# A change to a kernel

A Trainium2 kernel in Tile for eight cores. Each change is traced through the code before it is run; then its result is given, and at the end why.

## The inputs

From the reference program:

~~~python
D_MODEL = 1024
BATCH = 1
SEQ = 256
DEPTH = 2
RMS_EPS = 1e-6
ROPE_THETA = 500000.0
SSD_HEAD_DIM = 64
SSD_D_INNER = D_MODEL
SSD_HEADS = SSD_D_INNER // SSD_HEAD_DIM
SSD_GROUPS = 4
SSD_D_STATE = 128
SSD_CONV = 4
SSD_CHUNK = 256
SSD_CONV_DIM = SSD_D_INNER + 2 * SSD_GROUPS * SSD_D_STATE
DIL_PAIRS = ((128, 1), (512, 4), (2048, 16))
DIL_HEAD_DIM = 64
DIL_HEADS_PER_GROUP = 8
DIL_HEADS = DIL_HEADS_PER_GROUP * len(DIL_PAIRS)
DIL_QKV = DIL_HEADS * DIL_HEAD_DIM
DIL_OUT = DIL_HEADS_PER_GROUP * DIL_HEAD_DIM
MOBA_HEAD_DIM = 64
MOBA_WIDTH = D_MODEL
MOBA_HEADS = MOBA_WIDTH // MOBA_HEAD_DIM
MOBA_BLOCK = 256
MOBA_TOPK = 3
MOBA_Q_CHUNK = 16
EVEN_IN_SIZES = (SSD_D_INNER, SSD_CONV_DIM, SSD_HEADS, DIL_QKV, DIL_QKV, DIL_QKV, DIL_OUT)
EVEN_IN = sum(EVEN_IN_SIZES)
EVEN_MIX = SSD_D_INNER + DIL_OUT
ODD_IN = 4 * MOBA_WIDTH
N_EVEN = (DEPTH + 1) // 2
N_ODD = DEPTH // 2
kernel_name = "hybrid_ssd_dilated_moba_trunk"
~~~

The reference program's inputs, by name, type and shape, before any split over the cores:

~~~text
x: bfloat16 [1, 256, 1024]
even_norm_w: bfloat16 [1, 1024]
even_w_in: bfloat16 [1, 1024, 8208]
even_conv_w: bfloat16 [1, 2048, 4]
even_conv_b: bfloat16 [1, 2048]
even_dt_bias: bfloat16 [1, 16]
even_a_log: bfloat16 [1, 16]
even_d_skip: bfloat16 [1, 16]
even_ssd_norm_w: bfloat16 [1, 1024]
even_q_norm: bfloat16 [1, 64]
even_k_norm: bfloat16 [1, 64]
even_w_out: bfloat16 [1, 1536, 1024]
odd_norm_w: bfloat16 [1, 1024]
odd_w_in: bfloat16 [1, 1024, 4096]
odd_q_norm: bfloat16 [1, 64]
odd_k_norm: bfloat16 [1, 64]
odd_w_out: bfloat16 [1, 1024, 1024]
~~~

## The kernel

This version passes the check below.

~~~python
from contextlib import ExitStack
import ml_dtypes
import numpy as np
import concourse.bass as bass
from concourse import mybir
BF = mybir.dt.bfloat16
F32 = mybir.dt.float32
HF = mybir.dt.float16
ACT = mybir.ActivationFunctionType
ALU = mybir.AluOpType
AX = mybir.AxisListType
NEG = -1e30
EPS = 1e-6
def input_shard_spec():
    cores = ("core_a", "core_b", "hbm")
    return {
        "even_dt_bias": (None, cores),
        "even_a_log": (None, cores),
        "even_d_skip": (None, cores),
        "even_ssd_norm_w": (None, cores),
        "even_w_out": (None, None, cores),
        "odd_norm_w": (None, cores),
        "odd_w_out": (None, None, cores),
    }
def _tables():
    p = np.arange(128)[:, None]
    c = np.arange(128)[None, :]
    ident = (p == c).astype(np.float32)
    tri = (p <= c).astype(np.float32)
    ones = np.ones((128, 128), np.float32)
    strict = (p > c).astype(np.float32)
    mats = np.concatenate([ident, tri, ones, tri, strict], axis=1)
    d = p - c
    keep = [(d >= 0) & (d <= 63), (d >= 0) & (d <= 64), (d >= 1) & (d <= 64),
            (d >= 0) & (d % 2 == 0), (d >= 0) & (d % 8 == 0), d >= 0]
    masks = np.where(np.concatenate(keep, axis=1), 0.0, NEG).astype(np.float32)
    order = np.concatenate([2 * np.arange(128) + b for b in range(2)])
    inv = (500000.0 ** (-np.arange(8, dtype=np.float32) * 2.0 / 16)).astype(np.float32)
    rope = []
    for tok in (order, np.arange(256)):
        ang = tok.astype(np.float32)[:, None] * inv[None, :]
        co, si = np.cos(ang), np.sin(ang)
        cs = np.concatenate([co, co], axis=1).reshape(2, 128, 16)
        sn = np.concatenate([si, -si], axis=1).reshape(2, 128, 16)
        rope += [cs, sn]
    rope = np.stack(rope).transpose(2, 0, 1, 3).reshape(128, 128)
    return (
        mats.astype(np.float16),
        ident.astype(ml_dtypes.bfloat16),
        masks.astype(ml_dtypes.bfloat16),
        np.ascontiguousarray(rope.astype(np.float32)),
    )
def kernel(tc, ins, outs):
    nc = tc.nc
    mm = nc.tensor.matmul
    tp = nc.tensor.transpose
    V, S, G = nc.vector, nc.scalar, nc.gpsimd
    mats_np, identb_np, masks_np, rope_np = _tables()
    identb_d = nc.inline_tensor(identb_np, name="identb_tbl")
    mats_d = nc.inline_tensor(mats_np, name="mats_tbl")
    sel_np = np.zeros((8, 8), np.float32)
    for c in range(8):
        sel_np[c, c // 2 * 2:c // 2 * 2 + 2] = 1.0 / 256
    sel_d = nc.inline_tensor(sel_np, name="sel_tbl")
    masks_d = nc.inline_tensor(masks_np, name="masks_tbl")
    rope_d = nc.inline_tensor(rope_np, name="rope_tbl")
    groups = [list(range(8))]
    AG = "R p f -> S p R f"
    with ExitStack() as ctx:
        cp = ctx.enter_context(tc.sbuf_pool(name="cp", bufs=1))
        wk = ctx.enter_context(tc.sbuf_pool(name="wk", bufs=1))
        ps = ctx.enter_context(tc.tile_pool(name="ps", bufs=5, space=bass.MemoryType.PSUM))
        pacc = ctx.enter_context(tc.tile_pool(name="pacc", bufs=1, space=bass.MemoryType.PSUM))
        def bank(shape, dt=F32):
            return ps.tile(shape, dt, tag="ps", name="ps")
        ss_all = wk.tile([128, 8, 2], F32, name="ss_all")
        y_all = wk.tile([128, 8, 256], HF, name="y_all")
        o_all = wk.tile([64, 8, 256], HF, name="o_all")
        h1_all = [wk.tile([128, 8, 128], HF, name=f"h1_all{a}") for a in range(2)]
        ss1_all = wk.tile([128, 8, 2], F32, name="ss1_all")
        o1_all = [wk.tile([128, 8, 128], HF, name=f"o1_all{a}") for a in range(2)]
        fin_all = [wk.tile([128, 8, 128], BF, name=f"fin_all{a}") for a in range(2)]
        identb = cp.tile([128, 128], BF, name="identb")
        x_sb = wk.tile([128, 2, 1024], BF, name="x_sb")
        xr = ins["x"][0].rearrange("(a p) d -> p a d", p=128)
        mats = cp.tile([128, 640], HF, name="mats")
        rowA = cp.tile([1, 6], BF, name="rowA")
        rowQ = cp.tile([1, 4, 64], BF, name="rowQ")
        rowN = cp.tile([1, 2, 128], BF, name="rowN")
        cw = cp.tile([128, 3, 4], BF, name="cw")
        cb = cp.tile([1, 3, 128], BF, name="cb")
        nc.sync.dma_start(out=x_sb[:, 0, :], in_=xr[:, 0, :])
        nc.scalar.dma_start(out=identb[:], in_=identb_d[:, :])
        nc.scalar.dma_start(out=x_sb[:, 1, :], in_=xr[:, 1, :])
        S.preload_act_table_set("natural_log_exp_and_others")
        nc.scalar.dma_start(out=mats[:], in_=mats_d[:, :])
        ident = mats[:, 0:128]
        tri = mats[:, 128:256]
        T01 = mats[:, 128:384]
        ones = mats[:, 256:384]
        m01 = mats[:, 128:512]
        strict = mats[:, 512:640]
        pid = nc.sync.partition_id()
        par = pid // 2
        gpid = nc.gpsimd.partition_id()
        gpar = gpid // 2
        def load(eng, name, shape, src, dt=BF, pool=cp):
            t = pool.tile(shape, dt, name=name)
            eng.dma_start(out=t[:], in_=src)
            return t
        nw0 = load(G, "nw0", [128, 8], ins["even_norm_w"][0].rearrange("(p k) -> p k", k=8))
        cwr, cbr = ins["even_conv_w"][0], ins["even_conv_b"]
        G.dma_start(out=cw[:, 0, :], in_=cwr[bass.ds(gpid * 128, 128), :])
        G.dma_start(out=cw[:, 1:3, :], in_=cwr[1024:2048, :].rearrange("(j c) k -> c j k", j=2)[bass.ds(gpar * 128, 128), :, :])
        rope = load(G, "rope", [128, 4, 2, 16], rope_d[:, :].rearrange("p (a b c) -> p a b c", a=4, b=2), dt=F32)
        G.dma_start(out=cb[:, 0, :], in_=cbr[:, bass.ds(gpid * 128, 128)])
        G.dma_start(out=cb[:, 1:3, :], in_=cbr[:, 1024:2048].rearrange("o (j c) -> o j c", j=2)[:, :, bass.ds(gpar * 128, 128)])
        G.dma_start(out=rowN[:, 0, :], in_=ins["even_ssd_norm_w"][0:1, :])
        G.dma_start(out=rowN[:, 1, :], in_=ins["odd_norm_w"][0:1, :])
        for i, n in enumerate(("odd_q_norm", "odd_k_norm")):
            G.dma_start(out=rowQ[:, 2 + i, :], in_=ins[n][0:1, :])
        w0 = ins["even_w_in"][0]
        w0r = w0.rearrange("(p k) f -> p k f", k=8)
        w0h = w0[:, 3088:8208].rearrange("(p k) (j f) -> p k j f", k=8, f=512)
        wh = wk.tile([128, 8, 10, 64], BF, name="wh")
        wxbc = wk.tile([128, 3, 8, 128], BF, name="wxbc")
        wdt = wk.tile([128, 8, 2], BF, name="wdt")
        wz = wk.tile([128, 8, 128], BF, name="wz")
        def load_head(j):
            nc.sync.dma_start(out=wh[:, :, j, :], in_=w0h[:, :, j, bass.ds(pid * 64, 64)])
        nc.sync.dma_start(out=wdt[:], in_=w0r[:, :, bass.ds(pid * 2 + 3072, 2)])
        nc.sync.dma_start(out=wxbc[:, 0], in_=w0r[:, :, bass.ds(pid * 128 + 1024, 128)])
        nc.sync.dma_start(out=rowA[:, 0:2], in_=ins["even_dt_bias"][0:1, :])
        nc.sync.dma_start(out=rowA[:, 2:4], in_=ins["even_a_log"][0:1, :])
        nc.sync.dma_start(out=wxbc[:, 1], in_=w0r[:, :, bass.ds(par * 128 + 2048, 128)])
        nc.sync.dma_start(out=rowA[:, 4:6], in_=ins["even_d_skip"][0:1, :])
        nc.sync.dma_start(out=rowQ[:, 0, :], in_=ins["even_q_norm"][0:1, :])
        nc.sync.dma_start(out=wxbc[:, 2], in_=w0r[:, :, bass.ds(par * 128 + 2560, 128)])
        nc.sync.dma_start(out=rowQ[:, 1, :], in_=ins["even_k_norm"][0:1, :])
        for j in range(6):
            load_head(j)
        nc.sync.dma_start(out=wz[:], in_=w0r[:, :, bass.ds(pid * 128, 128)])
        masks = load(nc.sync, "masks", [128, 768], masks_d[:, :])
        sel = load(nc.sync, "sel", [128, 8], sel_d[bass.ds(pid, 1), :].broadcast_to([128, 8]), dt=F32)
        for j in (9, 6, 7, 8):
            load_head(j)
        x_own = load(nc.sync, "x_own", [128, 2, 128], xr[:, :, bass.ds(pid * 128, 128)])
        w_o0 = ins["even_w_out"][0]
        wo0 = load(nc.sync, "wo0", [128, 8, 128], w_o0[0:1024, :].rearrange("(r p) f -> p r f", p=128))
        wo0o = load(nc.sync, "wo0o", [64, 8, 128], w_o0[1024:1536, :].rearrange("(r p) f -> p r f", p=64))
        w1 = wk.tile([128, 8, 4, 128], BF, name="w1")
        w1r = ins["odd_w_in"][0].rearrange("(r p) (j f) -> p r j f", p=128, f=1024)
        wo1 = cp.tile([128, 8, 128], BF, name="wo1")
        def load_w1(j):
            nc.sync.dma_start(out=w1[:, :, j, :], in_=w1r[:, :, j, bass.ds(pid * 128, 128)])
        load_w1(0)
        cc = ctx.enter_context(
            tc.collective(
                replica_groups=groups,
                shared_outs=[ss_all[:], y_all[:], o_all[:], ss1_all[:]]
                + [t[:] for t in h1_all + o1_all + fin_all],
                sems=10,
            )
        )
        sems = list(cc.sems)
        def gather(i, dst, src, pat=AG):
            inc = cc.remote_dma_broadcast_einops(dst, src, remote_sem=sems[i], repeat=pat)
            cc.wait_inc(sems[i], inc, acquire=[dst])
        raw = wk.tile([128, 3, 259], HF, name="raw")
        qz = wk.tile([128, 2, 256], HF, name="qz")
        qz1 = wk.tile([128, 2, 256], HF, name="qz1")
        wrm = cp.tile([128, 512], BF, name="wrm")
        nhalf = cp.tile([128, 6], F32, name="nhalf")
        V.memset(wrm[:], 0.0)
        V.memset(nhalf[:], -0.5)
        V.memset(raw[:, :, 0:3], 0.0)
        V.memset(qz[:], 0.0)
        V.memset(qz1[:], 0.0)
        xaT = pacc.tile([128, 512], F32, name="xaT")
        pscs = [pacc.tile([128, 512], F32, tag=f"xa{a}", name=f"psc{a}") for a in range(2)]
        nw0f = cp.tile([128, 8], F32, name="nw0f")
        identf = cp.tile([128, 128], F32, name="identf")
        E = mybir.EngineType
        ctx.enter_context(tc.manual_schedule(engines={E.PE, E.DVE, E.Activation, E.Pool}))
        def warm(n):
            for _ in range(n):
                mm(xaT[:], wrm[:, 0:128], wrm[:], start=True, stop=True)
        ss0 = wk.tile([128, 2], F32, name="ss0")
        junk = wk.tile([128, 2, 1024], BF, name="junk")
        hT = wk.tile([128, 8, 256], HF, name="hT")
        pT = [bank([128, 4, 256], BF) for _ in range(2)]
        warm(6)
        for a in range(2):
            S.activation(junk[:, a, :], x_sb[:, a, :], ACT.Square, accum_out=ss0[:, a:a + 1])
            xv = x_sb[:, a, :].rearrange("t (p k) -> t k p", k=8)
            for k in range(8):
                tp(pT[k // 4][:, k % 4, 128 * a:128 * a + 128], xv[:, k, :], identb[:])
        V.tensor_copy(identf[:], identb[:])
        V.tensor_copy(nw0f[:], nw0[:])
        msr = wk.tile([128, 2, 2], F32, name="msr")
        ms0, r0 = msr[:, 0, :], msr[:, 1, :]
        rdiag = wk.tile([128, 2, 128], HF, name="rdiag")
        warm(6)
        def evac_h(k, eng):
            if eng is S:
                S.activation(hT[:, k, :], pT[k // 4][:, k % 4, :], ACT.Copy, scale=nw0f[:, k:k + 1])
            else:
                V.tensor_scalar(hT[:, k, :], pT[k // 4][:, k % 4, :], nw0f[:, k:k + 1], None, ALU.mult)
        evac_h(0, V)
        V.tensor_scalar(ms0, ss0[:], 1.0 / 1024, EPS, ALU.mult, ALU.add)
        S.activation(r0, ms0, ACT.Ln)
        S.activation(r0, r0, ACT.Exp, scale=-0.5)
        for k in (1, 2, 3):
            evac_h(k, V)
        for a in range(2):
            V.tensor_scalar(rdiag[:, a, :], ident, r0[:, a:a + 1], None, ALU.mult)
        for k in (5, 6, 7):
            evac_h(k, S)
        evac_h(4, V)
        hTp = hT[:].rearrange("p k (m b) -> p k b m", b=2)
        cwf = cp.tile([128, 3, 4], F32, name="cwf")
        V.tensor_copy(cwf[:], cw[:])
        diag = wk.tile([128, 3, 4, 128], HF, name="diag")
        for k in range(4):
            V.tensor_scalar(diag[:, 0, k, :], ident, cwf[:, 0, k:k + 1], None, ALU.mult)
            G.tensor_scalar(diag[:, 2, k, :], ident, cwf[:, 2, k:k + 1], None, ALU.mult)
        pdt = bank([128, 2, 2])
        for a in range(2):
            for k in range(8):
                mm(pdt[:, a, :], hT[:, k, 128 * a:128 * a + 128], wdt[:, k, :], start=k == 0, stop=k == 7)
        R0b = wk.tile([128, 256], F32, name="R0b")
        pR = bank([128, 256])
        mm(pR[:], ones, rdiag[:].rearrange("p a c -> p (a c)"), start=True, stop=True)
        S.copy(R0b[:], pR[:])
        pxs = [bank([128, 1, 256])]
        for k in range(8):
            mm(pxs[0][:, 0, :], wxbc[:, 0, k, :], hT[:, k, :], start=k == 0, stop=k == 7)
        bc = bank([128, 4])
        orow = ones[0:1, :]
        mm(bc[:, 0:4], orow, rowA[:, 0:4], start=True, stop=True)
        V.tensor_tensor(raw[:, 0, 3:259], pxs[0][:, 0, :], R0b[:], ALU.mult)
        bca = cp.tile([128, 4], F32, name="bca")
        V.tensor_copy(bca[:], bc[:])
        dtb = bca[:, 0:2]
        aneg = wk.tile([128, 2], F32, name="aneg")
        S.activation(aneg[:], bca[:, 2:4], ACT.Exp)
        dv = wk.tile([128, 2, 2], F32, name="dv")
        for a in range(2):
            V.scalar_tensor_tensor(dv[:, a, :], pdt[:, a, :], r0[:, a:a + 1], dtb, ALU.mult, ALU.add)
        dab = wk.tile([128, 4], F32, name="dab")
        dvf = dv[:].rearrange("p a h -> p (a h)")
        V.scalar_tensor_tensor(dab[:], dvf, -1.0, dvf, ALU.mult, ALU.max)
        S.activation(dab[:], dab[:], ACT.Exp, scale=-1.0)
        S.activation(dab[:], dab[:], ACT.Ln, bias=1.0)
        S.preload_act_table_set("exp_and_others")
        for k in range(4):
            V.tensor_scalar(diag[:, 1, k, :], ident, cwf[:, 1, k:k + 1], None, ALU.mult)
        dts = wk.tile([128, 2, 2], F32, name="dts")
        dtsf = dts[:].rearrange("p a h -> p (a h)")
        V.scalar_tensor_tensor(dtsf, dvf, 0.0, dab[:], ALU.max, ALU.add)
        av = wk.tile([128, 2, 2], F32, name="av")
        V.scalar_tensor_tensor(av[:], dts[:], -1.0, aneg[:].unsqueeze(1).broadcast_to([128, 2, 2]), ALU.mult, ALU.mult)
        av16 = wk.tile([128, 2, 2], HF, name="av16")
        G.tensor_copy(av16[:], av[:])
        dth = wk.tile([128, 2, 2], F32, name="dth")
        G.tensor_scalar(dth[:].rearrange("p a h -> p (a h)"), dtsf, 0.125, None, ALU.mult)
        pxs.append(bank([128, 2, 256]))
        for k in range(8):
            mm(pxs[1][:, 0, :], wxbc[:, 1, k, :], hT[:, k, :], start=k == 0, stop=k == 7)
        for k in range(8):
            mm(pxs[1][:, 1, :], wxbc[:, 2, k, :], hT[:, k, :], start=k == 0, stop=k == 7)
        act = wk.tile([128, 3, 256], HF, name="act")
        thc = wk.tile([128, 3, 256], F32, name="thc")
        onesr = mats[0:1, 256:384].unsqueeze(1).broadcast_to([1, 2, 128])
        def conv_mm(pc, j, jj):
            for k in range(4):
                mm(pc[:, jj, :], diag[:, j, k, :], raw[:, j, k:k + 256], start=k == 0, stop=False)
            mm(pc[:, jj, :], cb[0:1, j, :], onesr, start=False, stop=True)
        V.tensor_tensor(raw[:, 1, 3:259], pxs[1][:, 0, :], R0b[:], ALU.mult)
        V.tensor_tensor(raw[:, 2, 3:259], pxs[1][:, 1, :], R0b[:], ALU.mult)
        Ls = []
        for h in range(2):
            L = wk.tile([128, 2, 128], HF, name=f"L{h}")
            V.tensor_scalar(L[:, 0, :], strict, av[:, 0, h:h + 1], None, ALU.mult)
            V.tensor_scalar(L[:, 1, :], strict, av[:, 1, h:h + 1], None, ALU.mult)
            Ls.append(L)
        pcx = bank([128, 1, 256])
        conv_mm(pcx, 0, 0)
        S.activation(thc[:, 0:1, :], pcx[:], ACT.Tanh, scale=0.5)
        Es = []
        for h in range(2):
            L = Ls[h]
            pd = bank([128, 384])
            mm(pd[:, 0:256], L[:, 0, :], T01, start=True, stop=False)
            mm(pd[:, 128:256], av16[:, 1, h:h + 1].broadcast_to([128, 128]), tri, start=False, stop=False)
            mm(pd[:, 256:384], L[:, 1, :], tri, start=False, stop=True)
            e = wk.tile([128, 384], HF, name=f"E{h}")
            S.activation(e[:], pd[:], ACT.Exp)
            Es.append(e)
        def rope_tables(l, nh, rows):
            cwt = cp.tile([128, 2, 2, nh, 16], F32, name=f"cwt{l}")
            swt = cp.tile([128, 2, 2, nh, 16], F32, name=f"swt{l}")
            w32 = cp.tile([128, 2, 16], F32, name=f"w32{l}")
            G.tensor_scalar(w32[:, 0, :], rows[:, 0:16], 0.125, None, ALU.mult)
            G.tensor_copy(w32[:, 1, :], rows[:, 64:80])
            for u in range(2):
                for v in range(2):
                    n, b = (u, v) if l == 0 else (v, u)
                    for i, t in enumerate((cwt, swt)):
                        G.tensor_tensor(t[:, u, v],
                                        rope[:, 2 * l + i, b, :].unsqueeze(1).broadcast_to([128, nh, 16]),
                                        w32[:, n, :].unsqueeze(1).broadcast_to([128, nh, 16]), ALU.mult)
            return cwt, swt
        def col_weight(l, rows):
            wq = cp.tile([128, 1], F32, name=f"wq{l}")
            n = rows.shape[1]
            V.scalar_tensor_tensor(wq[:], rows[:, n - 2:n - 1], 0.125, rows[:, n - 1:n], ALU.mult, ALU.mult)
            V.memset(wq[0:16, :], 1.0)
            V.memset(wq[64:80, :], 1.0)
            return wq
        class Norm:
            def __init__(self, name, src, tables, wide=0):
                self.src = src
                self.n = n = src.shape[1]
                self.w = n + wide
                self.cwt, self.swt = [t.rearrange("p a h e -> p (a h) e") for t in tables]
                self.sq = wk.tile([128, n, 64], F32, name=f"sq{name}")
                self.ssq = wk.tile([128, self.w], F32, name=f"ssq{name}")
                self.rs = wk.tile([128, self.w], F32, name=f"rs{name}")
                self.ra = wk.tile([128, n, 16], F32, name=f"ra{name}")
                self.rb = wk.tile([128, n, 16], F32, name=f"rb{name}")
                self.rc = wk.tile([128, n, 16], F32, name=f"rc{name}")
                self.out = wk.tile([128, n, 64], HF, name=f"qn{name}")
            def square(self):
                S.activation(self.sq[:], self.src, ACT.Square)
            def turn(self):
                V.tensor_tensor(self.ra[:], self.src[:, :, 0:16], self.cwt, ALU.mult)
                V.tensor_tensor(self.rb[:], self.src[:, :, 0:16], self.swt, ALU.mult)
            def total(self):
                V.tensor_reduce(self.ssq[:, 0:self.n], self.sq[:], AX.X, ALU.add)
            def scale(self, eps):
                V.scalar_tensor_tensor(self.ssq[:, 0:self.n], self.ssq[:, 0:self.n], 1.0 / 64, eps, ALU.mult, ALU.add)
                G.tensor_tensor(self.rs[:], self.ssq[:], nhalf[:, 0:self.w], ALU.pow)
            def join(self):
                G.tensor_tensor(self.rc[:, :, 0:8], self.ra[:, :, 0:8], self.rb[:, :, 8:16], ALU.add)
                G.tensor_tensor(self.rc[:, :, 8:16], self.ra[:, :, 8:16], self.rb[:, :, 0:8], ALU.add)
            def finish(self):
                n = self.n
                V.tensor_tensor(self.out[:, :, 16:64], self.src[:, :, 16:64], self.rs[:, 0:n].unsqueeze(2).broadcast_to([128, n, 48]), ALU.mult)
                V.tensor_tensor(self.out[:, :, 0:16], self.rc[:], self.rs[:, 0:n].unsqueeze(2).broadcast_to([128, n, 16]), ALU.mult)
        bc2 = bank([128, 258])
        mm(bc2[:, 0:128], orow, rowQ[:, 0:2, :].rearrange("o a e -> o (a e)"), start=True, stop=False)
        mm(bc2[:, 128:256], orow, rowA[:, 4:6].unsqueeze(2).broadcast_to([1, 2, 64]), start=False, stop=False)
        for i in range(2):
            for hh in range(2):
                mm(bc2[64 * hh:64 * hh + 64, 256 + i:257 + i], rowQ[:, i, :], orow[:, 0:1], start=False, stop=i == 1)
        bcs = cp.tile([128, 258], F32, name="bcs")
        S.copy(bcs[:], bc2[:])
        cwt0, swt0 = rope_tables(0, 3, bcs)
        xsT, BT, CT = act[:, 0, :], act[:, 1, :], act[:, 2, :]
        V.scalar_tensor_tensor(act[:, 0:1, :], thc[:, 0:1, :], 1.0, pcx[:], ALU.add, ALU.mult)
        ddiag = wk.tile([128, 128], HF, name="ddiag")
        V.scalar_tensor_tensor(ddiag[:], bcs[:, 128:256], 0.5, ident, ALU.mult, ALU.mult)
        pperm = bank([128, 2, 2])
        idv = identf[:].rearrange("p (m b) -> p b m", b=2)
        for a in range(2):
            for b in range(2):
                mm(pperm[64 * a:64 * a + 64, b, :], idv[:, b], msr[:, :, a], start=True, stop=True)
        rh = wk.tile([128, 4], F32, name="rh")
        r0h = rh[:, 0:2]
        V.tensor_scalar(r0h, r0, 0.5, None, ALU.mult)
        V.tensor_scalar(rh[:, 2:4], pperm[:, :, 1], 0.5, None, ALU.mult)
        eps0 = wk.tile([128, 2, 3], F32, name="eps0")
        V.tensor_scalar(eps0[:], pperm[:, :, 0].unsqueeze(2).broadcast_to([128, 2, 3]), EPS, None, ALU.mult)
        eps0f = eps0[:].rearrange("p b h -> p (b h)")
        pcb2 = bank([128, 2, 256])
        def project(n):
            t = bank([128, 6, 64])
            for b in range(2):
                for k in range(8):
                    mm(t[:, 3 * b:3 * b + 3, :], hTp[:, k, b], wh[:, k, 3 * n:3 * n + 3, :], start=k == 0, stop=k == 7)
            return t
        conv_mm(pcb2, 1, 0)
        conv_mm(pcb2, 2, 1)
        S.activation(thc[:, 1:3, :], pcb2[:], ACT.Tanh, scale=0.5)
        pxt = bank([128, 2, 128], HF)
        for a in range(2):
            tp(pxt[:, a, :], xsT[:, 128 * a:128 * a + 128], ident)
        xdt = wk.tile([128, 2, 2, 64], HF, name="xdt")
        V.tensor_tensor(xdt[:], pxt[:].rearrange("p a (h e) -> p a h e", h=2), dth[:].unsqueeze(3).broadcast_to([128, 2, 2, 64]), ALU.mult)
        nq = Norm("q0", project(0)[:], (cwt0[:, 0], swt0[:, 0]))
        nq.square()
        V.scalar_tensor_tensor(act[:, 1:3, :], thc[:, 1:3, :], 1.0, pcb2[:], ALU.add, ALU.mult)
        pcb = bank([128, 384])
        mm(pcb[:, 0:256], BT[:, 0:128], CT, start=True, stop=False)
        mm(pcb[:, 256:384], BT[:, 128:256], CT[:, 128:256], start=False, stop=True)
        pn = bank([128, 132])
        mm(pn[:, 0:128], orow, rowQ[:, 2:4, :].rearrange("o a e -> o (a e)"), start=True, stop=False)
        for i in range(2):
            mm(pn[:, 128 + i:129 + i], rowN[:, i, :], orow[:, 0:1], start=False, stop=False)
        for i in range(2):
            for hh in range(2):
                mm(pn[64 * hh:64 * hh + 64, 130 + i:131 + i], rowQ[:, 2 + i, :], orow[:, 0:1], start=False, stop=i == 1)
        bcn = cp.tile([128, 132], F32, name="bcn")
        S.copy(bcn[:], pn[:])
        snw, nw1 = bcn[:, 128:129], bcn[:, 129:130]
        cbm = wk.tile([128, 384], HF, name="cbm")
        V.tensor_tensor(cbm[:], pcb[:], m01, ALU.mult)
        M = []
        for h in range(2):
            m = wk.tile([128, 384], HF, name=f"M{h}")
            V.tensor_tensor(m[:], cbm[:], Es[h][:], ALU.mult)
            M.append(m)
        nk = Norm("k0", project(1)[:], (cwt0[:, 1], swt0[:, 1]))
        nk.square()
        pz = bank([128, 2, 128])
        for a in range(2):
            for k in range(8):
                mm(pz[:, a, :], hT[:, k, 128 * a:128 * a + 128], wz[:, k, :], start=k == 0, stop=k == 7)
        thz = wk.tile([128, 2, 128], F32, name="thz")
        for a in range(2):
            S.activation(thz[:, a, :], pz[:, a, :], ACT.Tanh, scale=r0h[:, a:a + 1])
        nq.turn()
        nq.total()
        nq.join()
        nq.scale(eps0f)
        nk.turn()
        nk.total()
        nk.join()
        nk.scale(eps0f)
        py = bank([128, 2, 128])
        for a in range(2):
            mm(py[:, a, :], xsT[:, 128 * a:128 * a + 128], ddiag[:], start=True, stop=False)
            for h in range(2):
                hs = slice(64 * h, 64 * h + 64)
                mm(py[:, a, hs], M[h][:, 128 * a:128 * a + 128], xdt[:, 0, h, :], start=False, stop=a == 0 and h == 1)
                if a == 1:
                    mm(py[:, a, hs], M[h][:, 256:384], xdt[:, 1, h, :], start=False, stop=h == 1)
        for b in range(2):
            lo = 128 * (1 - b)
            mm(pscs[b][:, 0:256], identb[:], masks[:, lo:lo + 256], start=True, stop=False)
            mm(pscs[b][:, 256:512], identb[:], masks[:, 384:640], start=False, stop=False)
        sz = wk.tile([128, 2, 128], F32, name="sz")
        V.scalar_tensor_tensor(sz[:], thz[:], 1.0, pz[:], ALU.add, ALU.mult)
        yg = wk.tile([128, 2, 128], F32, name="yg")
        ssy = wk.tile([128, 2], F32, name="ssy")
        for a in range(2):
            V.scalar_tensor_tensor(yg[:, a, :], py[:, a, :], r0[:, a:a + 1], sz[:, a, :], ALU.mult, ALU.mult)
            S.activation(junk[:, a, 0:128], yg[:, a, :], ACT.Square, accum_out=ssy[:, a:a + 1])
        V.memset(w1[0:1, 0, 1:3, 0:1], 0.0)
        gather(0, ss_all[:], ssy[:])
        load_w1(1)
        load_w1(2)
        nq.finish()
        wq0 = col_weight(0, bcs)
        pvs = []
        def project_v(b):
            pv = bank([128, 4, 64])
            for k in range(8):
                mm(pv[:], hTp[:, k, b], wh[:, k, 6:10, :], start=k == 0, stop=k == 7)
            pvs.append(pv)
        project_v(0)
        pqT = bank([128, 4, 256], HF)
        qkT = wk.tile([128, 4, 256], HF, name="qkT")
        def transposed(nrm, i):
            for b in range(2):
                ts = slice(128 * b, 128 * b + 128)
                tp(pqT[:, i, ts], nrm.out[:, 3 * b:3 * b + 2, :].rearrange("p h e -> p (h e)"), ident)
                tp(pqT[0:64, 2 + i, ts], nrm.out[:, 3 * b + 2, :], ident)
        transposed(nq, 0)
        project_v(1)
        V.tensor_scalar(qz[0:64, 0, :], pqT[0:64, 0, :], wq0[0:64, :], None, ALU.mult)
        S.activation(qz[64:128, 1, :], pqT[64:128, 0, :], ACT.Copy, scale=wq0[64:128, :])
        nk.finish()
        V.tensor_scalar(qkT[0:64, 2, :], pqT[0:64, 2, :], wq0[0:64, :], None, ALU.mult)
        transposed(nk, 1)
        vs = wk.tile([128, 2, 3, 64], HF, name="vs")
        sg = wk.tile([128, 2, 64], F32, name="sg")
        thg = wk.tile([128, 2, 64], F32, name="thg")
        S.activation(vs[:, 0], pvs[0][:, 0:3, :], ACT.Copy, scale=rh[:, 2:3])
        S.copy(qkT[:, 1, :], pqT[:, 1, :])
        V.tensor_copy(qkT[0:64, 3, :], pqT[0:64, 3, :])
        S.activation(thg[:, 0, :], pvs[0][:, 3, :], ACT.Tanh, scale=rh[:, 2:3])
        S.activation(thg[:, 1, :], pvs[1][:, 3, :], ACT.Tanh, scale=rh[:, 3:4])
        ssw = wk.tile([128, 2, 8], F32, name="ssw")
        ssg = wk.tile([128, 2], F32, name="ssg")
        for a in range(2):
            V.tensor_tensor_reduce(out=ssw[:, a, :], in0=ss_all[:, :, a], in1=sel[:], op0=ALU.mult, op1=ALU.add,
                                   scale=1.0, scalar=4 * EPS, accum_out=ssg[:, a:a + 1])
        rho = wk.tile([128, 2], F32, name="rho")
        G.tensor_tensor(rho[:], ssg[:], nhalf[:, 0:2], ALU.pow)
        for b in range(2):
            V.scalar_tensor_tensor(sg[:, b, :], thg[:, b, :], 1.0, pvs[b][:, 3, :], ALU.add, ALU.mult)
        for b in range(2):
            ts = slice(128 * b, 128 * b + 128)
            psc = pscs[b]
            mm(psc[:, 0:256], qz[:, 0, ts], qkT[:, 1, :], start=False, stop=False)
            mm(psc[:, 256:384], qz[:, 1, ts], qkT[:, 1, ts], start=False, stop=False)
            mm(psc[:, 384:512], qkT[0:64, 2, ts], qkT[0:64, 3, ts], start=False, stop=True)
        Ps, dens = [], []
        den = wk.tile([128, 2], F32, name="den0")
        for b in range(2):
            nm = wk.tile([128, 1], F32, name=f"nm{b}")
            V.tensor_reduce(nm[:], pscs[b][:], AX.X, ALU.max, negate=True)
            P = wk.tile([128, 4, 128], HF, name=f"P{b}")
            S.activation(P[:].rearrange("p a c -> p (a c)"), pscs[b][:], ACT.Exp, bias=nm[:], accum_out=den[:, b:b + 1])
            Ps.append(P)
        yn = wk.tile([128, 2, 128], HF, name="yn")
        pyT = bank([128, 2, 128], HF)
        for a in range(2):
            V.tensor_scalar(yn[:, a, :], yg[:, a, :], rho[:, a:a + 1], None, ALU.mult)
            tp(pyT[:, a, :], yn[:, a, :], ident)
        yT = wk.tile([128, 256], HF, name="yT")
        V.tensor_scalar(yT[:], pyT[:].rearrange("p a t -> p (a t)"), snw, None, ALU.mult)
        gather(1, y_all[:], yT[:])
        S.activation(vs[:, 1], pvs[1][:, 0:3, :], ACT.Copy, scale=rh[:, 3:4])
        rden = wk.tile([128, 2], F32, name="rden")
        V.reciprocal(rden[:], den[:])
        V.scalar_tensor_tensor(rden[:], rden[:], 2.0, rh[:, 2:4], ALU.mult, ALU.mult)
        V.tensor_tensor(sg[:], sg[:], rden[:].unsqueeze(2).broadcast_to([128, 2, 64]), ALU.mult)
        pPTs = []
        for b in range(2):
            pPT = bank([128, 4, 128], HF)
            for j in range(4):
                tp(pPT[:, j, :], Ps[b][:, j, :], ident)
            pPTs.append(pPT)
        PTs = []
        for b in range(2):
            PT = wk.tile([128, 4, 128], HF, name=f"PT{b}")
            (V.tensor_copy if b == 0 else S.copy)(PT[:], pPTs[b][:])
            PTs.append(PT)
        oT = wk.tile([64, 256], HF, name="oT")
        oTv = oT[:].rearrange("p (m b) -> p b m", b=2)
        pos = bank([128, 2, 64])
        poT = bank([64, 2, 128], HF)
        for b in range(2):
            PT = PTs[b]
            mm(pos[:, b, :], PT[:, 0, :], vs[:, 0, 0, :], start=True, stop=False)
            mm(pos[:, b, :], PT[:, 1, :], vs[:, 1, 0, :], start=False, stop=False)
            mm(pos[:, b, :], PT[:, 2, :], vs[:, b, 1, :], start=False, stop=False)
            mm(pos[:, b, :], PT[:, 3, :], vs[:, b, 2, :], start=False, stop=True)
        og = wk.tile([128, 2, 64], HF, name="og")
        V.tensor_tensor(og[:], pos[:], sg[:], ALU.mult)
        for b in range(2):
            tp(poT[:, b, :], og[:, b, :], ident)
        V.tensor_copy(oTv, poT[:])
        V.memset(w1[0:1, 0, 3, 0:1], 0.0)
        gather(2, o_all[:], oT[:])
        load_w1(3)
        cwt1, swt1 = rope_tables(1, 2, bcn)
        wq1 = col_weight(1, bcn)
        xa = [pacc.tile([128, 512], F32, tag=f"xa{a}", name=f"xa{a}") for a in range(2)]
        xa = [t[:, 0:128] for t in xa]
        xTs = [bank([128, 128])[:] for _ in range(2)]
        for a in range(2):
            ts = slice(128 * a, 128 * a + 128)
            mm(xTs[a], x_own[:, a, :], identb[:], start=True, stop=False)
            mm(xa[a], identb[:], x_own[:, a, :], start=True, stop=False)
        for a in range(2):
            ts = slice(128 * a, 128 * a + 128)
            for r in range(8):
                mm(xTs[a], wo0[:, r, :], y_all[:, r, ts], start=False, stop=False)
        warm(4)
        h1T = wk.tile([128, 256], HF, name="h1T")
        sq1 = wk.tile([128, 256], HF, name="sq1")
        pss = bank([128, 2])
        for a in range(2):
            ts = slice(128 * a, 128 * a + 128)
            for r in range(8):
                mm(xTs[a], wo0o[:, r, :], o_all[:, r, ts], start=False, stop=r == 7)
            V.tensor_scalar(h1T[:, ts], xTs[a], nw1, None, ALU.mult)
            S.activation(sq1[:, ts], xTs[a], ACT.Square)
            gather(3 + a, h1_all[a][:], h1T[:, ts])
        for a in range(2):
            ts = slice(128 * a, 128 * a + 128)
            mm(pss[:, a:a + 1], sq1[:, ts], ones[:, 0:1], start=True, stop=True)
        ss1 = wk.tile([128, 2], F32, name="ss1")
        V.tensor_copy(ss1[:], pss[:])
        V.memset(wo1[0:1, 0, 0:1], 0.0)
        warm(5)
        gather(5, ss1_all[:], ss1[:])
        nc.sync.dma_start(out=wo1[:], in_=ins["odd_w_out"][0].rearrange("(r p) f -> p r f", p=128))
        pqT1 = bank([128, 2, 256], HF)
        kT1 = wk.tile([128, 256], HF, name="kT1")
        v1 = wk.tile([128, 2, 128], HF, name="v1")
        norms = []
        pvg = []
        for a in range(2):
            p1 = bank([128, 4, 64])
            for r in range(8):
                mm(p1[:].rearrange("p (j h) e -> p j (h e)", j=2), h1_all[a][:, r, :], w1[:, r, 0:2], start=r == 0, stop=r == 7)
            norms.append(Norm(f"1{a}", p1[:], (cwt1[:, a], swt1[:, a]), 2 if a == 0 else 0))
            norms[a].square()
            norms[a].turn()
            if a == 0:
                ms1 = norms[0].ssq[:, 4:6]
                V.tensor_reduce(ms1, ss1_all[:].rearrange("p r a -> p a r"), AX.X, ALU.add)
                V.tensor_scalar(ms1, ms1, 1.0 / 1024, EPS, ALU.mult, ALU.add)
                eps1 = wk.tile([128, 2], F32, name="eps1")
                V.tensor_scalar(eps1[:], ms1, EPS, None, ALU.mult)
            norms[a].total()
            norms[a].join()
            norms[a].scale(eps1[:, a:a + 1].broadcast_to([128, 4]))
        r1 = norms[0].rs[:, 4:6]
        for a in range(2):
            p1 = bank([128, 2, 128])
            for r in range(8):
                mm(p1[:], h1_all[a][:, r, :], w1[:, r, 2:4], start=r == 0, stop=r == 7)
            pvg.append(p1)
        def add_l0(a):
            ts = slice(128 * a, 128 * a + 128)
            for r in range(8):
                mm(xa[a], y_all[:, r, ts], wo0[:, r, :], start=False, stop=False)
            for r in range(8):
                mm(xa[a], o_all[:, r, ts], wo0o[:, r, :], start=False, stop=False)
        add_l0(0)
        r1h = wk.tile([128, 2], F32, name="r1h")
        pscs, Ps, dens, sg1, thgs = [], [], [], [], []
        for a in range(2):
            ts = slice(128 * a, 128 * a + 128)
            n = 128 * (a + 1)
            norms[a].finish()
            qn = norms[a].out
            for j in range(2):
                tp(pqT1[:, j, ts], qn[:, 2 * j:2 * j + 2, :].rearrange("p h e -> p (h e)"), ident)
            if a == 0:
                V.tensor_scalar(r1h[:], r1, 0.5, None, ALU.mult)
                for aa in range(2):
                    V.tensor_scalar(v1[:, aa, :], pvg[aa][:, 0, :], r1h[:, aa:aa + 1], None, ALU.mult)
            V.tensor_scalar(qz1[0:64, 0, ts], pqT1[0:64, 0, ts], wq1[0:64, :], None, ALU.mult)
            S.copy(kT1[:, ts], pqT1[:, 1, ts])
            S.activation(qz1[64:128, 1, ts], pqT1[64:128, 0, ts], ACT.Copy, scale=wq1[64:128, :])
            psc = bank([128, 2, n])
            for h in range(2):
                mm(psc[:, h, n - 128:n], identb[:], masks[:, 640:768], start=h == 0, stop=False)
            for h in range(2):
                for j in range(a + 1):
                    js = slice(128 * j, 128 * j + 128)
                    mm(psc[:, h, js], qz1[:, h, ts], kT1[:, js], start=False, stop=h == 1 and j == a)
            pscs.append(psc)
            thg = wk.tile([128, 128], F32, name=f"thg1{a}")
            S.activation(thg[:], pvg[a][:, 1, :], ACT.Tanh, scale=r1h[:, a:a + 1])
            thgs.append(thg)
        for a in range(2):
            n = 128 * (a + 1)
            psc = pscs[a]
            nm = wk.tile([128, 2], F32, name=f"nm1{a}")
            V.tensor_reduce(nm[:], psc[:], AX.X, ALU.max, negate=True)
            P = wk.tile([128, 2, n], HF, name=f"P1{a}")
            den = wk.tile([128, 2], F32, name=f"den1{a}")
            for h in range(2):
                S.activation(P[:, h, :], psc[:, h, :], ACT.Exp, bias=nm[:, h:h + 1], accum_out=den[:, h:h + 1])
            Ps.append(P)
            dens.append(den)
        for a in range(2):
            sgt = wk.tile([128, 2, 64], F32, name=f"sg1{a}")
            V.scalar_tensor_tensor(sgt[:].rearrange("p h e -> p (h e)"), thgs[a][:], 1.0, pvg[a][:, 1, :], ALU.add, ALU.mult)
            sg1.append(sgt)
        add_l0(1)
        o1T = wk.tile([128, 256], HF, name="o1T")
        for a in range(2):
            ts = slice(128 * a, 128 * a + 128)
            n = 128 * (a + 1)
            pPT = bank([128, 2, n], HF)
            PT = wk.tile([128, 2, n], HF, name=f"PT1{a}")
            for h in range(2):
                for j in range(a + 1):
                    js = slice(128 * j, 128 * j + 128)
                    tp(pPT[:, h, js], Ps[a][:, h, js], ident)
            if a == 0:
                V.tensor_copy(PT[:], pPT[:])
            else:
                V.tensor_copy(PT[:, 0, :], pPT[:, 0, :])
                S.copy(PT[:, 1, :], pPT[:, 1, :])
            rden = wk.tile([128, 2], F32, name=f"rden1{a}")
            V.reciprocal(rden[:], dens[a][:])
            V.tensor_scalar(rden[:], rden[:], r1[:, a:a + 1], None, ALU.mult)
            V.tensor_tensor(sg1[a][:], sg1[a][:], rden[:].unsqueeze(2).broadcast_to([128, 2, 64]), ALU.mult)
            po = bank([128, 2, 64])
            for h in range(2):
                for j in range(a + 1):
                    js = slice(128 * j, 128 * j + 128)
                    mm(po[:, h, :], PT[:, h, js], v1[:, j, 64 * h:64 * h + 64], start=j == 0, stop=j == a)
            og = wk.tile([128, 2, 64], HF, name=f"og1{a}")
            V.tensor_tensor(og[:], po[:], sg1[a][:], ALU.mult)
            poT = bank([128, 128], HF)
            tp(poT[:], og[:].rearrange("p h e -> p (h e)"), ident)
            V.tensor_copy(o1T[:, ts], poT[:])
            gather(6 + a, o1_all[a][:], o1T[:, ts])
        fin = wk.tile([128, 2, 128], BF, name="fin")
        for a in range(2):
            for r in range(8):
                mm(xa[a], o1_all[a][:, r, :], wo1[:, r, :], start=False, stop=r == 7)
            V.tensor_copy(fin[:, a, :], xa[a])
            gather(8 + a, fin_all[a][:], fin[:, a, :])
            (nc.sync, nc.scalar)[a].dma_start(out=outs[0][0, 128 * a:128 * a + 128, :], in_=fin_all[a][:].rearrange("p r d -> p (r d)"))
~~~

## The check

Each version is built for the chip and then run in the instruction-level simulator with its race detector on. The run must end, and the outputs must be finite and agree with the reference within bounds. A version can fail by a data race, a semaphore race, a deadlock, NaN or inf, wrong values, a read of memory that it has not written, or a refusal by the build. The simulator fills memory that was never written with NaN and refuses most reads of bytes that still belong to an earlier tile. Tile gives a tile its slot at its first write; tiles of one tag take their slots in the order in which the code first writes them, while other ready work may be reordered; a deadlock over slots is found when the kernel is built.

## Change 1, to the kernel above

~~~diff
--- before.py
+++ after.py
@@ -272,11 +272,21 @@
         act = wk.tile([128, 3, 256], HF, name="act")
         thc = wk.tile([128, 3, 256], F32, name="thc")
         onesr = mats[0:1, 256:384].unsqueeze(1).broadcast_to([1, 2, 128])
-        def conv_mm(pc, j, jj):
+        def conv_bias(pc, j, jj):
+            mm(pc[:, jj, :], cb[0:1, j, :], onesr, start=jj == 0, stop=False)
+        def conv_mm(pc, j, jj, last):
             for k in range(4):
-                mm(pc[:, jj, :], diag[:, j, k, :], raw[:, j, k:k + 256], start=k == 0, stop=False)
-            mm(pc[:, jj, :], cb[0:1, j, :], onesr, start=False, stop=True)
-        V.tensor_tensor(raw[:, 1, 3:259], pxs[1][:, 0, :], R0b[:], ALU.mult)
+                mm(pc[:, jj, :], diag[:, j, k, :], raw[:, j, k:k + 256], start=False, stop=last and k == 3)
+        pcx = bank([128, 1, 256])
+        conv_bias(pcx, 0, 0)
+        conv_mm(pcx, 0, 0, True)
+        S.activation(thc[:, 0:1, :], pcx[:], ACT.Tanh, scale=0.5)
+        pcb2 = bank([128, 2, 256])
+        conv_bias(pcb2, 1, 0)
+        conv_bias(pcb2, 2, 1)
+        conv_mm(pcb2, 1, 0, False)
+        conv_mm(pcb2, 2, 1, True)
+        S.activation(thc[:, 1:3, :], pcb2[:], ACT.Tanh, scale=0.5)
         V.tensor_tensor(raw[:, 2, 3:259], pxs[1][:, 1, :], R0b[:], ALU.mult)
         Ls = []
         for h in range(2):
@@ -284,9 +294,6 @@
             V.tensor_scalar(L[:, 0, :], strict, av[:, 0, h:h + 1], None, ALU.mult)
             V.tensor_scalar(L[:, 1, :], strict, av[:, 1, h:h + 1], None, ALU.mult)
             Ls.append(L)
-        pcx = bank([128, 1, 256])
-        conv_mm(pcx, 0, 0)
-        S.activation(thc[:, 0:1, :], pcx[:], ACT.Tanh, scale=0.5)
         Es = []
         for h in range(2):
             L = Ls[h]
@@ -341,9 +348,9 @@
             def scale(self, eps):
                 V.scalar_tensor_tensor(self.ssq[:, 0:self.n], self.ssq[:, 0:self.n], 1.0 / 64, eps, ALU.mult, ALU.add)
                 G.tensor_tensor(self.rs[:], self.ssq[:], nhalf[:, 0:self.w], ALU.pow)
-            def join(self):
-                G.tensor_tensor(self.rc[:, :, 0:8], self.ra[:, :, 0:8], self.rb[:, :, 8:16], ALU.add)
-                G.tensor_tensor(self.rc[:, :, 8:16], self.ra[:, :, 8:16], self.rb[:, :, 0:8], ALU.add)
+            def join(self, eng=G):
+                eng.tensor_tensor(self.rc[:, :, 0:8], self.ra[:, :, 0:8], self.rb[:, :, 8:16], ALU.add)
+                eng.tensor_tensor(self.rc[:, :, 8:16], self.ra[:, :, 8:16], self.rb[:, :, 0:8], ALU.add)
             def finish(self):
                 n = self.n
                 V.tensor_tensor(self.out[:, :, 16:64], self.src[:, :, 16:64], self.rs[:, 0:n].unsqueeze(2).broadcast_to([128, n, 48]), ALU.mult)
@@ -373,27 +380,58 @@
         eps0 = wk.tile([128, 2, 3], F32, name="eps0")
         V.tensor_scalar(eps0[:], pperm[:, :, 0].unsqueeze(2).broadcast_to([128, 2, 3]), EPS, None, ALU.mult)
         eps0f = eps0[:].rearrange("p b h -> p (b h)")
-        pcb2 = bank([128, 2, 256])
-        def project(n):
-            t = bank([128, 6, 64])
-            for b in range(2):
-                for k in range(8):
-                    mm(t[:, 3 * b:3 * b + 3, :], hTp[:, k, b], wh[:, k, 3 * n:3 * n + 3, :], start=k == 0, stop=k == 7)
-            return t
-        conv_mm(pcb2, 1, 0)
-        conv_mm(pcb2, 2, 1)
-        S.activation(thc[:, 1:3, :], pcb2[:], ACT.Tanh, scale=0.5)
+        def project(t, n, b):
+            for k in range(8):
+                mm(t[:, 3 * b:3 * b + 3, :], hTp[:, k, b], wh[:, k, 3 * n:3 * n + 3, :], start=k == 0, stop=k == 7)
+        V.scalar_tensor_tensor(act[:, 1:3, :], thc[:, 1:3, :], 1.0, pcb2[:], ALU.add, ALU.mult)
+        pq = bank([128, 6, 64])
+        project(pq, 0, 0)
         pxt = bank([128, 2, 128], HF)
         for a in range(2):
             tp(pxt[:, a, :], xsT[:, 128 * a:128 * a + 128], ident)
         xdt = wk.tile([128, 2, 2, 64], HF, name="xdt")
         V.tensor_tensor(xdt[:], pxt[:].rearrange("p a (h e) -> p a h e", h=2), dth[:].unsqueeze(3).broadcast_to([128, 2, 2, 64]), ALU.mult)
-        nq = Norm("q0", project(0)[:], (cwt0[:, 0], swt0[:, 0]))
-        nq.square()
-        V.scalar_tensor_tensor(act[:, 1:3, :], thc[:, 1:3, :], 1.0, pcb2[:], ALU.add, ALU.mult)
         pcb = bank([128, 384])
         mm(pcb[:, 0:256], BT[:, 0:128], CT, start=True, stop=False)
         mm(pcb[:, 256:384], BT[:, 128:256], CT[:, 128:256], start=False, stop=True)
+        project(pq, 0, 1)
+        nq = Norm("q0", pq[:], (cwt0[:, 0], swt0[:, 0]))
+        nq.square()
+        cbm = wk.tile([128, 384], HF, name="cbm")
+        V.tensor_tensor(cbm[:], pcb[:], m01, ALU.mult)
+        M = []
+        for h in range(2):
+            m = wk.tile([128, 384], HF, name=f"M{h}")
+            V.tensor_tensor(m[:], cbm[:], Es[h][:], ALU.mult)
+            M.append(m)
+        py = bank([128, 2, 128])
+        for a in range(2):
+            mm(py[:, a, :], xsT[:, 128 * a:128 * a + 128], ddiag[:], start=True, stop=False)
+            for h in range(2):
+                hs = slice(64 * h, 64 * h + 64)
+                mm(py[:, a, hs], M[h][:, 128 * a:128 * a + 128], xdt[:, 0, h, :], start=False, stop=a == 0 and h == 1)
+                if a == 1:
+                    mm(py[:, a, hs], M[h][:, 256:384], xdt[:, 1, h, :], start=False, stop=h == 1)
+        pk = bank([128, 6, 64])
+        for b in range(2):
+            project(pk, 1, b)
+        nk = Norm("k0", pk[:], (cwt0[:, 1], swt0[:, 1]))
+        nk.square()
+        pz = bank([128, 2, 128])
+        for a in range(2):
+            for k in range(8):
+                mm(pz[:, a, :], hT[:, k, 128 * a:128 * a + 128], wz[:, k, :], start=k == 0, stop=k == 7)
+        thz = wk.tile([128, 2, 128], F32, name="thz")
+        for a in range(2):
+            S.activation(thz[:, a, :], pz[:, a, :], ACT.Tanh, scale=r0h[:, a:a + 1])
+        nq.turn()
+        nq.total()
+        nq.join()
+        nq.scale(eps0f)
+        nk.turn()
+        nk.total()
+        nk.join()
+        nk.scale(eps0f)
         pn = bank([128, 132])
         mm(pn[:, 0:128], orow, rowQ[:, 2:4, :].rearrange("o a e -> o (a e)"), start=True, stop=False)
         for i in range(2):
@@ -404,38 +442,6 @@
         bcn = cp.tile([128, 132], F32, name="bcn")
         S.copy(bcn[:], pn[:])
         snw, nw1 = bcn[:, 128:129], bcn[:, 129:130]
-        cbm = wk.tile([128, 384], HF, name="cbm")
-        V.tensor_tensor(cbm[:], pcb[:], m01, ALU.mult)
-        M = []
-        for h in range(2):
-            m = wk.tile([128, 384], HF, name=f"M{h}")
-            V.tensor_tensor(m[:], cbm[:], Es[h][:], ALU.mult)
-            M.append(m)
-        nk = Norm("k0", project(1)[:], (cwt0[:, 1], swt0[:, 1]))
-        nk.square()
-        pz = bank([128, 2, 128])
-        for a in range(2):
-            for k in range(8):
-                mm(pz[:, a, :], hT[:, k, 128 * a:128 * a + 128], wz[:, k, :], start=k == 0, stop=k == 7)
-        thz = wk.tile([128, 2, 128], F32, name="thz")
-        for a in range(2):
-            S.activation(thz[:, a, :], pz[:, a, :], ACT.Tanh, scale=r0h[:, a:a + 1])
-        nq.turn()
-        nq.total()
-        nq.join()
-        nq.scale(eps0f)
-        nk.turn()
-        nk.total()
-        nk.join()
-        nk.scale(eps0f)
-        py = bank([128, 2, 128])
-        for a in range(2):
-            mm(py[:, a, :], xsT[:, 128 * a:128 * a + 128], ddiag[:], start=True, stop=False)
-            for h in range(2):
-                hs = slice(64 * h, 64 * h + 64)
-                mm(py[:, a, hs], M[h][:, 128 * a:128 * a + 128], xdt[:, 0, h, :], start=False, stop=a == 0 and h == 1)
-                if a == 1:
-                    mm(py[:, a, hs], M[h][:, 256:384], xdt[:, 1, h, :], start=False, stop=h == 1)
         for b in range(2):
             lo = 128 * (1 - b)
             mm(pscs[b][:, 0:256], identb[:], masks[:, lo:lo + 256], start=True, stop=False)
@@ -482,6 +488,7 @@
         V.tensor_copy(qkT[0:64, 3, :], pqT[0:64, 3, :])
         S.activation(thg[:, 0, :], pvs[0][:, 3, :], ACT.Tanh, scale=rh[:, 2:3])
         S.activation(thg[:, 1, :], pvs[1][:, 3, :], ACT.Tanh, scale=rh[:, 3:4])
+        S.activation(vs[:, 1], pvs[1][:, 0:3, :], ACT.Copy, scale=rh[:, 3:4])
         ssw = wk.tile([128, 2, 8], F32, name="ssw")
         ssg = wk.tile([128, 2], F32, name="ssg")
         for a in range(2):
@@ -513,11 +520,6 @@
         yT = wk.tile([128, 256], HF, name="yT")
         V.tensor_scalar(yT[:], pyT[:].rearrange("p a t -> p (a t)"), snw, None, ALU.mult)
         gather(1, y_all[:], yT[:])
-        S.activation(vs[:, 1], pvs[1][:, 0:3, :], ACT.Copy, scale=rh[:, 3:4])
-        rden = wk.tile([128, 2], F32, name="rden")
-        V.reciprocal(rden[:], den[:])
-        V.scalar_tensor_tensor(rden[:], rden[:], 2.0, rh[:, 2:4], ALU.mult, ALU.mult)
-        V.tensor_tensor(sg[:], sg[:], rden[:].unsqueeze(2).broadcast_to([128, 2, 64]), ALU.mult)
         pPTs = []
         for b in range(2):
             pPT = bank([128, 4, 128], HF)
@@ -529,6 +531,10 @@
             PT = wk.tile([128, 4, 128], HF, name=f"PT{b}")
             (V.tensor_copy if b == 0 else S.copy)(PT[:], pPTs[b][:])
             PTs.append(PT)
+        rden = wk.tile([128, 2], F32, name="rden")
+        V.reciprocal(rden[:], den[:])
+        V.scalar_tensor_tensor(rden[:], rden[:], 2.0, rh[:, 2:4], ALU.mult, ALU.mult)
+        V.tensor_tensor(sg[:], sg[:], rden[:].unsqueeze(2).broadcast_to([128, 2, 64]), ALU.mult)
         oT = wk.tile([64, 256], HF, name="oT")
         oTv = oT[:].rearrange("p (m b) -> p b m", b=2)
         pos = bank([128, 2, 64])
@@ -560,7 +566,6 @@
             ts = slice(128 * a, 128 * a + 128)
             for r in range(8):
                 mm(xTs[a], wo0[:, r, :], y_all[:, r, ts], start=False, stop=False)
-        warm(4)
         h1T = wk.tile([128, 256], HF, name="h1T")
         sq1 = wk.tile([128, 256], HF, name="sq1")
         pss = bank([128, 2])
@@ -577,7 +582,6 @@
         ss1 = wk.tile([128, 2], F32, name="ss1")
         V.tensor_copy(ss1[:], pss[:])
         V.memset(wo1[0:1, 0, 0:1], 0.0)
-        warm(5)
         gather(5, ss1_all[:], ss1[:])
         nc.sync.dma_start(out=wo1[:], in_=ins["odd_w_out"][0].rearrange("(r p) f -> p r f", p=128))
         pqT1 = bank([128, 2, 256], HF)
@@ -591,7 +595,6 @@
                 mm(p1[:].rearrange("p (j h) e -> p j (h e)", j=2), h1_all[a][:, r, :], w1[:, r, 0:2], start=r == 0, stop=r == 7)
             norms.append(Norm(f"1{a}", p1[:], (cwt1[:, a], swt1[:, a]), 2 if a == 0 else 0))
             norms[a].square()
-            norms[a].turn()
             if a == 0:
                 ms1 = norms[0].ssq[:, 4:6]
                 V.tensor_reduce(ms1, ss1_all[:].rearrange("p r a -> p a r"), AX.X, ALU.add)
@@ -599,8 +602,9 @@
                 eps1 = wk.tile([128, 2], F32, name="eps1")
                 V.tensor_scalar(eps1[:], ms1, EPS, None, ALU.mult)
             norms[a].total()
-            norms[a].join()
             norms[a].scale(eps1[:, a:a + 1].broadcast_to([128, 4]))
+            norms[a].turn()
+            norms[a].join(V)
         r1 = norms[0].rs[:, 4:6]
         for a in range(2):
             p1 = bank([128, 2, 128])
@@ -613,7 +617,6 @@
                 mm(xa[a], y_all[:, r, ts], wo0[:, r, :], start=False, stop=False)
             for r in range(8):
                 mm(xa[a], o_all[:, r, ts], wo0o[:, r, :], start=False, stop=False)
-        add_l0(0)
         r1h = wk.tile([128, 2], F32, name="r1h")
         pscs, Ps, dens, sg1, thgs = [], [], [], [], []
         for a in range(2):
@@ -625,11 +628,10 @@
                 tp(pqT1[:, j, ts], qn[:, 2 * j:2 * j + 2, :].rearrange("p h e -> p (h e)"), ident)
             if a == 0:
                 V.tensor_scalar(r1h[:], r1, 0.5, None, ALU.mult)
-                for aa in range(2):
-                    V.tensor_scalar(v1[:, aa, :], pvg[aa][:, 0, :], r1h[:, aa:aa + 1], None, ALU.mult)
             V.tensor_scalar(qz1[0:64, 0, ts], pqT1[0:64, 0, ts], wq1[0:64, :], None, ALU.mult)
             S.copy(kT1[:, ts], pqT1[:, 1, ts])
-            S.activation(qz1[64:128, 1, ts], pqT1[64:128, 0, ts], ACT.Copy, scale=wq1[64:128, :])
+            V.tensor_scalar(qz1[64:128, 1, ts], pqT1[64:128, 0, ts], wq1[64:128, :], None, ALU.mult)
+            V.tensor_scalar(v1[:, a, :], pvg[a][:, 0, :], r1h[:, a:a + 1], None, ALU.mult)
             psc = bank([128, 2, n])
             for h in range(2):
                 mm(psc[:, h, n - 128:n], identb[:], masks[:, 640:768], start=h == 0, stop=False)
@@ -656,7 +658,6 @@
             sgt = wk.tile([128, 2, 64], F32, name=f"sg1{a}")
             V.scalar_tensor_tensor(sgt[:].rearrange("p h e -> p (h e)"), thgs[a][:], 1.0, pvg[a][:, 1, :], ALU.add, ALU.mult)
             sg1.append(sgt)
-        add_l0(1)
         o1T = wk.tile([128, 256], HF, name="o1T")
         for a in range(2):
             ts = slice(128 * a, 128 * a + 128)
@@ -687,6 +688,8 @@
             tp(poT[:], og[:].rearrange("p h e -> p (h e)"), ident)
             V.tensor_copy(o1T[:, ts], poT[:])
             gather(6 + a, o1_all[a][:], o1T[:, ts])
+        add_l0(0)
+        add_l0(1)
         fin = wk.tile([128, 2, 128], BF, name="fin")
         for a in range(2):
             for r in range(8):
~~~

### Trace

**Step 1. The hunks, in order.**
- Hunk 1 (272): `conv_mm` is split into `conv_bias` and `conv_mm(..., last)`. `pcx` and `pcb2` (tag `ps`), their matmuls and both Tanh calls move up. One line on `raw[:, 1, 3:259]` leaves and `raw[:, 2, 3:259]` stays below.
- Hunk 2: the old `pcx` block goes.
- Hunk 3: `join` takes an engine.
- Hunk 4: `project(t, n, b)` fills a given tile. `act[:, 1:3]`, `pq`, `pxt`, `pcb`, `cbm`, `M`, `py`, `pk`, `pz` and the Norm calls are reordered, with `pn` after them.
- Hunk 5: the old copies of those blocks go.
- Hunks 6 to 8: `vs[:, 1]` moves earlier and `rden` later.
- Hunks 9 and 10: `warm(4)` and `warm(5)` go.
- Hunks 11 and 12: layer 1 `turn` and `join(V)` follow `scale`.
- Hunks 13 to 17: `add_l0` moves after the `o1` gathers, `v1` is written per `a`, and one `qz1` half moves to V.

**Step 2. Start flags of the new convolution.** For `pcx`, `conv_bias(pcx, 0, 0)` has `start=True`, then four matmuls accumulate with k = 0..3, and k = 3 has `stop=True`. For `pcb2`, `[128, 2, 256]` F32 is 2048 bytes, one bank. `conv_bias(pcb2, 1, 0)` starts and `conv_bias(pcb2, 2, 1)` has `start=False`. Does the second bias add onto stale data? The Trainium skill's PSUM page says a first matmul clears the written bits of the whole 2 KiB bank over the quadrants it writes. Columns 256:512 therefore have clear bits, and the second bias overwrites them. The eight tap matmuls then add to set bits. The flags hold. The bias operands `cb[0:1, j, :]` and `onesr` have one partition each and 256 output columns, as before.

**Step 3. Operands of the taps.** `mm(pc[:, jj, :], diag[:, j, k, :], raw[:, j, k:k + 256], ...)` reads `diag` and `raw`. `diag[:, 0]` is written by V and `diag[:, 2]` by G before `pdt`. `diag[:, 1]` is written by V after the second Ln. All three precede hunk 1.

Who writes `raw`? Columns 0:3 of all j come from `V.memset(raw[:, :, 0:3], 0.0)`. For j = 0, columns 3:259 come from `V.tensor_tensor(raw[:, 0, 3:259], pxs[0][:, 0, :], R0b[:], ALU.mult)`, which stands before `bca`. So the `pcx` group reads written bytes: k = 0 reads 0:256 and k = 3 reads 3:259.

**Step 4. `raw` for j = 1.** `conv_mm(pcb2, 1, 0, False)` reads `raw[:, 1, 0:256]`, `1:257`, `2:258` and `3:259`. The passing kernel's writer was `V.tensor_tensor(raw[:, 1, 3:259], pxs[1][:, 0, :], R0b[:], ALU.mult)`. The diff marks that line with a minus. Does a plus line restore it? Hunk 1 counts 11 old lines and 21 new: three context lines, two for `conv_bias`, the `conv_mm` definition, its `for` and its `mm`, four for `pcx`, six for `pcb2`, and three context lines beginning with `raw[:, 2, ...]`. That is 21, with no place for the missing line. No other hunk names `raw[:, 1`. Nothing in the new version writes columns 3:259 of j = 1. The product in `pxs[1][:, 0, :]` is computed and never read.

**Step 5. `raw` for j = 2.** `conv_mm(pcb2, 2, 1, True)` stands above `V.tensor_tensor(raw[:, 2, 3:259], pxs[1][:, 1, :], R0b[:], ALU.mult)`. Can the write still come first? Tile takes dependencies from the order of the code, so the earlier read and later write form a write-after-read pair, and V waits for PE. The taps read bytes 3:259 of j = 2 before their only write.

**Step 6. What those bytes hold.** `raw` is `wk.tile([128, 3, 259], HF, name="raw")` in a pool with `bufs=1` under its own tag, so no earlier tile of that tag held them, and `wk` lives to the end. Its slot comes with the memset of the pad. The bytes have no other owner whose data could be left there; the simulator's fill for unwritten memory is NaN.

With k = 0, moving column 0 is `raw[:, 1, 0]`, a zero, and column 3 is the first unwritten element. For an output column, each partition's NaN enters the sum. The zeros off the diagonal of `diag` do not remove it, since 0 times NaN is NaN. `pcb2` is NaN from k = 0 on for columns 3:256, and k = 3 covers column 0 as well. `S.activation(thc[:, 1:3, :], pcb2[:], ACT.Tanh, scale=0.5)` carries it on, then `act[:, 1:3]`, `BT`, `CT`, `pcb`, `cbm`, `M`, `py`, `yg` and `ssy`, which is gathered to all cores.

**Step 7. Could the build stop earlier on slots?** Tag `ps` has 5 slots. At `pd` for h = 1, the unfinished ones are `pxs[1]`, `pcx`, `pcb2` and the two `pd`: five. The six before them (`pT` twice, `pdt`, `pR`, `pxs[0]`, `bc`) have all their readers above hunk 1. `bc2` needs one back: `pxs[1]` is freed by the `raw[:, 2]` line, which waits only for taps already issued, and `pd` by Exp. `pperm` finds the other. `pq` follows the two `act` lines that free `pcx` and `pcb2`.

Later `pq`, `pk`, `py`, `pz` and `pn` are open together, five in all, while `pxt` and `pcb` are freed by `xdt` and `cbm`, both written above `pk`. `pn` is freed by `S.copy(bcn[:], pn[:])`. `project_v(0)` follows the `sz` and `yg` reads and `nq.finish()`. No cycle shows.

**Step 8. Remaining places.** `snw` and `nw1` come from `bcn`, written before `yT` and `h1T` use them. `vs[:, 1]` reads `pvs[1]` after `project_v(1)` and before its use in `pos`. `rden` sits after the `PT` copies and before `og`.

In layer 1, `eps1` is written before `scale` for a = 0, and `rs[:, 4:6]` still gets `ms1`. `join(V)` reads SBUF tiles only. V reading `pqT1[64:128]` with `wq1[64:128]` takes one PSUM tensor input and a pointer scalar, which the PSUM page allows. `v1[:, 0]` and `v1[:, 1]` are both written before the `po` matmuls. `psc` for a = 0 takes a slot after `norms[0].finish()` frees the first `p1`, and for a = 1 after the second.

`add_l0` still accumulates into `xa[a]` after its `start=True` matmul and before the `wo1` matmuls, with each `xa` in its own bank. The two `warm` calls wrote only `xaT`, which nothing reads.

**Step 9. Weighing.** The flags, slots and layer 1 moves close. What remains is certain on every schedule: the tap matmuls read `raw[:, 1, 3:259]`, which nothing writes, and `raw[:, 2, 3:259]`, which is written afterwards. These bytes belong to `raw` itself and not to an earlier tile, so the stale-bytes refusal does not apply by the printed rule; the fill is met as NaN in `pcb2` and the first Tanh over it. The same cause could be reported as a read of unwritten memory, and that is the nearest alternative. The forecast is a failure by NaN on the way, at the convolution of B and C.

Verdict before the run: it produces NaN or inf (chance of passing: 2 in 100).

### Result

The version read memory that it had not written, or went out of bounds.

~~~text
concourse.bass_interp.WorkerFailure: Worker process crashed during simulation: 1 (exit code 1), 2 (exit code 1), 3 (exit code 1), 4 (exit code 1), 5 (exit code 1), 6 (exit code 1), 7 (exit code 1), 8 (exit code 1)
Worker 1 raised RuntimeError: Attempt to read data for sbuf tensor raw_185 (id: 37) accessed memory that's partially uninitialized
(The other workers' errors are in this exception's `raised`, and on stderr.)
~~~

## Trying a fix

Steps 4 and 5 found it: the message's partly uninitialized `raw_185` is `raw`, whose columns 3:259 for j = 1 and j = 2 lack writes before the `pcb2` taps. Both products must precede the taps that read them; placing both above `conv_mm(pcb2, 1, 0, False)` keeps the convolution early.

~~~diff
--- before.py
+++ after.py
@@ -282,4 +282,6 @@
         conv_mm(pcx, 0, 0, True)
         S.activation(thc[:, 0:1, :], pcx[:], ACT.Tanh, scale=0.5)
+        V.tensor_tensor(raw[:, 1, 3:259], pxs[1][:, 0, :], R0b[:], ALU.mult)
+        V.tensor_tensor(raw[:, 2, 3:259], pxs[1][:, 1, :], R0b[:], ALU.mult)
         pcb2 = bank([128, 2, 256])
         conv_bias(pcb2, 1, 0)
@@ -288,5 +290,4 @@
         conv_mm(pcb2, 2, 1, True)
         S.activation(thc[:, 1:3, :], pcb2[:], ACT.Tanh, scale=0.5)
-        V.tensor_tensor(raw[:, 2, 3:259], pxs[1][:, 1, :], R0b[:], ALU.mult)
         Ls = []
         for h in range(2):
~~~

Both products now precede the eight `pcb2` taps, and their inputs `pxs[1]` and `R0b` are produced earlier, so every tap reads written bytes. V waits only for matmuls already issued, and the products release `pxs[1]` before `bc2` needs a slot. No tile is added. The remaining risk is a fault the crash hid, such as in the moved layer 1 lines; their order and counts were recounted without finding one. Chance of passing: 92 in 100.

The patched version passed the check.

The run confirms that the program completes with accepted values, race checks included; the patched version was not run on a chip. It cures the fault and gives up no part of the change: both convolution groups still stand above `Ls` and `pd`. The two hunks ran together, so neither is proven alone, and the pass does not show which tap was refused. No second place lacks its write.

## Why change 1 failed

Each block of `raw` needs its own write above the taps that read it; the rule comes from the check's refusal of unwritten memory. In the first kernel both products stood above `conv_mm(pcb2, ...)`, and Tile ordered each tap behind its writer.

A chip would be harmed: by the code, columns 3:259 of block 1 are never written and those of block 2 are written too late, so B and C would be built from whatever SBUF held (not run).

The trace in hindsight. The cause was reached, but the forecast kind of failure was not: the result is a refused read, and NaN was forecast. Steps 4 and 5 decided it; the recount of 21 new lines holds.

Step 9 is false in "the fill is met as NaN in `pcb2`": the simulator refused the read of `raw` before any NaN was reported. The step did name the unwritten read as its nearest alternative. Step 6 is false in the same way in "`pcb2` is NaN from k = 0 on for columns 3:256": the refused read stopped the run before a NaN could be carried on.

Step 7 is false in "the unfinished ones are `pxs[1]`, `pcx`, `pcb2` and the two `pd`: five". The last readers of `pxs[1]` and of the first `pd` stand above the second `pd`, which leaves three.

Step 1 is false in "Hunks 13 to 17": the diff of change 1 has 16 hunks, and the last one, at old line 687, adds both `add_l0` calls. Nothing later rests on that number.

The build of the failing version finished, and the patched version passed with the same order of `ps` tiles, so the doubt over a slot deadlock is settled. The pass also bears out the layer 1 moves of step 8.

To carry over. When a block of matmuls is moved up past elementwise writes, list for each index of the tile read the line that now writes it, and check that it still exists and stands above the read. A partly written tile that is read can be refused at the read itself, ahead of any NaN.
